# A change to a kernel

A Trainium2 kernel in raw Bass. Each change is traced through the code before it is run; then its result is given, and at the end why.

## The inputs

From the reference program:

~~~python
D_MODEL = 1024
BATCH = 1
SEQ = 256
DEPTH = 1
D_MIX = D_MODEL
D_ATTN = D_MIX // 2
HEAD_DIM_ATTN = 64
N_HEADS_ATTN = D_ATTN // HEAD_DIM_ATTN
D_MLSTM = D_MIX - D_ATTN
HEAD_DIM_MLSTM = 128
N_HEADS_MLSTM = D_MLSTM // HEAD_DIM_MLSTM
IN_SPLITS = (D_ATTN, 2 * D_ATTN, 3 * D_ATTN, 3 * D_ATTN + D_MLSTM, 3 * D_ATTN + 2 * D_MLSTM,
             3 * D_ATTN + 3 * D_MLSTM, 3 * D_ATTN + 3 * D_MLSTM + N_HEADS_MLSTM)
D_IN = 3 * D_ATTN + 3 * D_MLSTM + 2 * N_HEADS_MLSTM
DILATED_BRANCHES = ((128, 1), (512, 4), (2048, 16))
MAX_WINDOW = 2048
Q_BLOCK = 128
CONV_K = 4
MLSTM_CHUNK = 64
N_EXPERTS = 32
TOP_K = 4
D_FF = D_MODEL
SWIGLU_LIMIT = 7.0
SWIGLU_ALPHA = 1.702
EXPERT_BLOCK = 128
EPS = 1e-6
kernel_name = 'hybrid_dilated_attn_mlstm_moe'
_drawn_inputs = setup_inputs
def setup_inputs(seed: int = 0) -> dict:
    key = jax.random.key(seed)
    ks = jax.random.split(key, 20)
    def nrm(k, shape, scale):
        return scale * jax.random.normal(k, shape, jnp.float32)
    L = DEPTH
    return {
        'x': nrm(ks[0], (BATCH, SEQ, D_MODEL), 1.0),
        'norm1_g': 1.0 + nrm(ks[1], (L, D_MODEL), 0.1),
        'w_in': nrm(ks[2], (L, D_MODEL, D_IN), D_MODEL ** -0.5),
        'q_norm_g': 1.0 + nrm(ks[3], (L, HEAD_DIM_ATTN), 0.1),
        'k_norm_g': 1.0 + nrm(ks[4], (L, HEAD_DIM_ATTN), 0.1),
        'conv_w': nrm(ks[5], (L, CONV_K, D_MLSTM), CONV_K ** -0.5),
        'conv_b': nrm(ks[6], (L, D_MLSTM), 0.02),
        'w_mq': nrm(ks[7], (L, N_HEADS_MLSTM, HEAD_DIM_MLSTM, HEAD_DIM_MLSTM), HEAD_DIM_MLSTM ** -0.5),
        'w_mk': nrm(ks[8], (L, N_HEADS_MLSTM, HEAD_DIM_MLSTM, HEAD_DIM_MLSTM), HEAD_DIM_MLSTM ** -0.5),
        'b_igate': nrm(ks[9], (L, N_HEADS_MLSTM), 0.1),
        'b_fgate': jnp.linspace(3.0, 6.0, N_HEADS_MLSTM)[None, :] + nrm(ks[10], (L, N_HEADS_MLSTM), 0.1),
        'mh_norm_g': 1.0 + nrm(ks[11], (L, N_HEADS_MLSTM, HEAD_DIM_MLSTM), 0.1),
        'w_out': nrm(ks[12], (L, D_MIX, D_MODEL), D_MIX ** -0.5),
        'norm2_g': 1.0 + nrm(ks[13], (L, D_MODEL), 0.1),
        'w_router': nrm(ks[14], (L, D_MODEL, N_EXPERTS), D_MODEL ** -0.5),
        'b_router': nrm(ks[15], (L, N_EXPERTS), 0.01),
        'w_gate_up': nrm(ks[16], (L, N_EXPERTS, D_MODEL, 2 * D_FF), D_MODEL ** -0.5),
        'b_gate_up': nrm(ks[17], (L, N_EXPERTS, 2 * D_FF), 0.02),
        'w_down': nrm(ks[18], (L, N_EXPERTS, D_FF, D_MODEL), D_FF ** -0.5),
        'b_down': nrm(ks[19], (L, N_EXPERTS, D_MODEL), 0.02),
    }
def setup_inputs(seed=0):
    import zlib
    import numpy as np
    out = dict(_drawn_inputs(seed))
    spreads = {}
    factors = {'b_igate': 64.0, 'b_gate_up': 5.54, 'b_down': 6.461}
    for name, (base, spread) in spreads.items():
        noise = np.random.default_rng([zlib.crc32(name.encode()), seed]).standard_normal(out[name].shape)
        drawn = base * np.exp(spread * noise) if base else spread * noise
        out[name] = __import__('jax').numpy.asarray(drawn.astype(out[name].dtype))
    for name, factor in factors.items():
        out[name] = (out[name] * factor).astype(out[name].dtype)
    return out
~~~

## The kernel

This version passes the check below. Parts that the changes do not touch are left out, as marked.

~~~python
from contextlib import ExitStack
import numpy as np
import concourse.bass as bass
from concourse import mybir
F32 = mybir.dt.float32
BF16 = mybir.dt.bfloat16
I32 = mybir.dt.int32
U32 = mybir.dt.uint32
ALU = mybir.AluOpType
ACT = mybir.ActivationFunctionType
AX = mybir.AxisListType
P = 128
SEQ = 256
D = 1024
T = SEQ // P
KD = D // P
HALF = D // 2
BANK = 512
HA, DA = 8, 64
HM, DM = 4, 128
TAPS = 4
NE, TOPK = 32, 4
FF = D
CAP = 64
ACC = (2, 3, 4, 5)
TURN = (0, 1, 6, 7)
RUN = 2
DRUN = 4
GUN = KD // RUN
DN = KD // DRUN
KINDS = GUN + DN
PIECES = 12
PIECE = RUN * 2 * FF
LAP = 2
LAPS = 14
LAST = NE - 1 - LAP * LAPS
LOADS_A_LAP = KINDS * LAP // PIECES
TINT = (1, 0)
PAIRS = HA // 2
ROUNDS = SEQ // CAP
LIMIT, ALPHA = 7.0, 1.702
EPS = 1e-6
MASKED = -1e30
TAKEN = 1000.0
SW = P + SEQ
WINS = 4
WARM = (5, 4)
RANK = (ACC[2], 6)
ROWS_AT = (7, ACC[3])
# ... lines 50 to 59 left out
def tint(n):
    return TINT[(n - 1) % LAP]
LOAD_ORDER = [(n, k) for n in range(NE - 2) for k in range(KINDS)] + [(n, k) for n in (NE - 2, NE - 1) for k in range(GUN)] \
    + [(n, GUN + c) for n in (NE - 2, NE - 1) for c in range(DN)]
TURN_OF = {nk: i for i, nk in enumerate(LOAD_ORDER)}
def piece_of(n, k):
    return TURN_OF[n, k] % PIECES
def loads_before(n, k):
    return TURN_OF[n, k] // PIECES
IN_HALVES = (piece_of(2, 0), piece_of(2, 1), piece_of(2, GUN))
PIECE_LOADS = [len(range(s, KINDS * NE, PIECES)) + (s in IN_HALVES) for s in range(PIECES)]
def layer_kernel(nc, x, norm1_g, w_in, q_norm_g, k_norm_g, conv_w, conv_b, w_mq, w_mk, b_igate, b_fgate,
                 mh_norm_g, w_out, norm2_g, w_router, b_router, w_gate_up, b_gate_up, w_down, b_down,
                 attn_bias, out):
    with ExitStack() as ctx:
        def sb(name, shape, dt=F32):
            return ctx.enter_context(nc.sbuf_tensor(name, shape, dt))
        def sem(name):
            return ctx.enter_context(nc.semaphore(name))
        ring = sb("ring", [P, PIECES * PIECE])
        def gu_half(s):
            return ring[:, s * PIECE:(s + 1) * PIECE].rearrange("p (j n) -> p j n", j=RUN)
        def down_piece(s):
            return ring[:, s * PIECE:(s + 1) * PIECE].rearrange("p (k n) -> p k n", k=DRUN)
        win = ring[:, 0:4 * PIECE].rearrange("p (b k n) -> p b k n", b=WINS, k=KD)
        wout = [ring[:, s * PIECE:(s + 1) * PIECE].rearrange("p (k n) -> p k n", k=4) for s in (8, 10)]
# ... lines 86 to 92 left out
        PADW = SEQ + TAPS - 1
# ... lines 94 to 119 left out
        mix_flat = ring[:, 11 * PIECE + KD * SEQ:12 * PIECE]
        mix_t = mix_flat.rearrange("p (k n) -> p k n", k=KD)
        rows_i, rows_f, rows_l, rows_b, ones_r = (mix_flat[0:HM, i * SEQ:(i + 1) * SEQ] for i in range(5))
        late = sb("late", [P, 2 * BANK])
        om = late[:, :].rearrange("p (t n) -> p t n", t=T)
        bdn = late[:, 0:BANK]
        act_t = late[:, 0:BANK]
        y_sb = late[:, BANK:2 * BANK]
        xe_flat = sb("xe_t", [P, BANK])
        xe_t = xe_flat[:, :].rearrange("p (k n) -> p k n", k=KD)
        last_t = xe_flat[:, :]
        slot_i = xe_flat[:, 0:2 * CAP].bitcast(I32)
        expert_i = xe_flat[:, 2 * CAP:2 * CAP + NE].bitcast(I32)
        s_sb = sb("s_sb", [P, len(TINT), SEQ])
        gate_t = s_sb[:, 1, 0:P]
        bgu = sb("bgu", [P, BANK])
        row_of = sb("row_of", [P, CAP])
        pickg = sb("pickg", [P, T, 2 * CAP])
# ... lines 138 to 144 left out
        part_t = gate_buf[:, T * TOPK * NE:T * TOPK * NE + T * P].rearrange("p (t n) -> p t n", t=T)
        sig_buf = sb("sig_g", [P, BANK])
        sig_g = sig_buf[:, :]
        rows_a = sig_buf[0:HM, 0:SEQ]
        squares = sig_buf[:, :]
        if_parts = sig_buf[:, SEQ:2 * SEQ]
        up_buf = sb("up_c", [P, BANK])
# ... lines 152 to 155 left out
        qkg = sb("qkg", [P, 2])
        ident = sb("ident", [P, P])
        ones = sb("ones", [P, P])
        before = s_sb[:, 0, 0:P]
        slot = sb("slot", [P, 2 * CAP])
        expert_no = sb("expert_no", [P, NE])
        vec = sb("vec", [P, ROWS])
# ... lines 163 to 181 left out
        gate = sb("gate", [P, T, NE])
        pos = sb("pos", [P, T, NE])
# ... lines 184 to 186 left out
        bank = [ctx.enter_context(nc.psum_tensor(f"bank{i}", [P, BANK], F32)) for i in range(8)]
# ... lines 188 to 197 left out
        ld_bdn = sem("ld_bdn")
        ld_piece = [sem(f"ld_piece{s}") for s in range(PIECES)]
        ld_last = sem("ld_last")
        ld_bgu = sem("ld_bgu")
        pool_step = sem("pool_step")
        consts = sem("consts")
        dve_step = sem("dve_step")
# ... lines 205 to 217 left out
        z_xm = sem("z_xm")
        z_if = sem("z_if")
        z_v = sem("z_v")
        z_fill = sem("z_fill")
# ... lines 222 to 283 left out
        gates_ready = sem("gates_ready")
        ranks = sem("ranks")
        gate_turned = sem("gate_turned")
        bank6_read = sem("bank6_read")
        pmax_ready = sem("pmax_ready")
        pmax_turned = sem("pmax_turned")
        flag_ready = sem("flag_ready")
        pos_ready = sem("pos_ready")
        picked = sem("picked")
        picked_t0 = sem("picked_t0")
        gathered_q0 = sem("gathered_q0")
        xr_other = sem("xr_other")
        xe_early = sem("xe_early")
        pickg_ready = sem("pickg_ready")
        gathered = sem("gathered")
        xr_ready = sem("xr_ready")
        xr_turned = sem("xr_turned")
        xe_ready = sem("xe_ready")
        gu_used = sem("gu_used")
        gu_row_used = sem("gu_row_used")
        d_rows_used = sem("d_rows_used")
# ... lines 305 to 315 left out
        d_used = sem("d_used")
        y_spread = sem("y_spread")
# ... lines 318 to 321 left out
        BLOCKS = [0, HALF, 3 * HALF, 2 * HALF, 4 * HALF, 5 * HALF]
        def overflow(eng):
            eng.wait_ge(flag_ready, 1)
            return eng.value_load(flag[0:1, 0:1], min_val=0, max_val=1)
        block = ctx.enter_context(nc.Block())
        @block.sync
        def _(sp):
            def load_gu(e, h, s):
                sp.dma_start(gu_half(s), w_gate_up[0, e, h * RUN * P:(h + 1) * RUN * P, :].rearrange("(p j) n -> p j n", j=RUN))\
                    .then_inc(ld_piece[s], 16)
            def load_d(e, c, s, halves=False):
                rows = w_down[0, e, c * DRUN * P:(c + 1) * DRUN * P, :].rearrange("(p j) n -> p j n", j=DRUN)
                if halves:
                    sp.dma_start(down_piece(s)[:, 0:DRUN // 2, :], rows[:, 0:DRUN // 2, :]).then_inc(ld_piece[s], 16)
                    sp.dma_start(down_piece(s)[:, DRUN // 2:DRUN, :], rows[:, DRUN // 2:DRUN, :]).then_inc(ld_last, 16)
                else:
                    sp.dma_start(down_piece(s), rows).then_inc(ld_piece[s], 16)
            def load_win(b):
                sp.dma_start(win[:, b % WINS, :, :], w_in0[:, :, BLOCKS[b]:BLOCKS[b] + HALF]).then_inc(ld_win[b], 16)
# ... lines 341 to 370 left out
            for b in (4, 5):
                sp.wait_ge(z_q, 2 * (b - WINS) + 2)
                load_win(b)
            for b, used, n in ((2, z_xm, 2), (3, z_v, 2), (0, z_fill, 2)):
                sp.wait_ge(used, n)
                load_gu(0, b, b)
                if b == 2:
                    for i in range(4):
                        sp.dma_start(bgu[i * NE:(i + 1) * NE, :], b_gate_up[0, :, i * BANK:(i + 1) * BANK]).then_inc(ld_bgu, 16)
            sp.wait_ge(qkm, 4)
            load_d(0, 0, 4)
            sp.wait_ge(z_fill, 4)
            load_gu(0, 1, 1)
            sp.wait_ge(mix_a, 4)
# ... lines 385 to 392 left out
            sp.wait_ge(mix_m, HM)
            for g in range(2 * T):
                sp.dma_start(bdn[g * NE:(g + 1) * NE, :], b_down[0, :, (g % 2) * BANK:(g % 2 + 1) * BANK]).then_inc(ld_bdn, 16)
            sp.wait_ge(mixed, 4)
            load_d(1, 0, 10)
            sp.wait_ge(logit_parts, T)
            load_d(1, 1, 11)
            def free_of(base, n, k):
                at = TURN_OF[n, k] - PIECES
                m, was = LOAD_ORDER[at]
                if was >= GUN:
                    return d_used, DN * base + DN * m + was - GUN + 1
                return gu_used, GUN * base + GUN * m + was + 1
            def next_gu(base, far, n):
                for h in range(GUN):
                    used, count = free_of(base, n, h)
                    sp.wait_ge(used, count + (GUN if used is gu_used else DN) * far)
                    load_gu(far + n, h, piece_of(n, h))
            def next_d(base, far, n):
                for c in range(DN):
                    used, count = free_of(base, n, GUN + c)
                    sp.wait_ge(used, count + (GUN if used is gu_used else DN) * far)
                    load_d(far + n, c, piece_of(n, GUN + c), n == NE - 1 and c == DN - 1)
            def third(base, round_no):
                n = 2
                for h in range(2):
                    s = piece_of(n, h)
                    rows = w_gate_up[0, n, h * RUN * P:(h + 1) * RUN * P, :].rearrange("(p j) n -> p j n", j=RUN)
                    sp.wait_ge(gu_row_used, 2 * round_no + h + 1)
                    sp.dma_start(gu_half(s)[:, 0:1, :], rows[:, 0:1, :]).then_inc(ld_piece[s], 16)
                    sp.wait_ge(gu_used, GUN * base + h + 1)
                    sp.dma_start(gu_half(s)[:, 1:RUN, :], rows[:, 1:RUN, :]).then_inc(ld_piece[s], 16)
                for h in range(2, GUN):
                    sp.wait_ge(gu_used, GUN * base + h + 1)
                    load_gu(n, h, piece_of(n, h))
                s = piece_of(n, GUN)
                rows = w_down[0, n, 0:DRUN * P, :].rearrange("(p j) n -> p j n", j=DRUN)
                sp.wait_ge(d_rows_used, round_no + 1)
                sp.dma_start(down_piece(s)[:, 0:DRUN // 2, :], rows[:, 0:DRUN // 2, :]).then_inc(ld_piece[s], 16)
                sp.wait_ge(d_used, DN * base + 1)
                sp.dma_start(down_piece(s)[:, DRUN // 2:DRUN, :], rows[:, DRUN // 2:DRUN, :]).then_inc(ld_piece[s], 16)
                sp.wait_ge(d_used, DN * base + DN)
                load_d(n, 1, piece_of(n, GUN + 1))
            def weights(base, round_no):
                third(base, round_no)
                with sp.Fori(0, LAP * (LAPS - 1), LAP) as far:
                    for n in range(3, 3 + LAP):
                        next_gu(base, far, n)
                        next_d(base, far, n)
                for n in range(3 + LAP * (LAPS - 1), NE - 2):
                    next_gu(base, 0, n)
                    next_d(base, 0, n)
                next_gu(base, 0, NE - 2)
                next_gu(base, 0, NE - 1)
                next_d(base, 0, NE - 2)
                next_d(base, 0, NE - 1)
            weights(0, 0)
            more = overflow(sp)
            with sp.If(more > 0):
                with sp.Fori(1, ROUNDS) as r:
# ... lines 453 to 456 left out
                            load_gu(n, h, piece_of(n, h))
                        for c in range(DN):
                            load_d(n, c, piece_of(n, GUN + c))
                    weights(base, r)
            for t in range(T):
                for c in range(2):
                    sp.wait_ge(x_final, 2 * t + c + 1)
                    sp.dma_start(out[0, t * P:(t + 1) * P, c * BANK:(c + 1) * BANK],
                                 xres[:, t, c * BANK:(c + 1) * BANK]).then_inc(stored, 16)
            sp.wait_ge(stored, 16 * 2 * T)
        @block.gpsimd
# ... lines 468 to 498 left out
        def _(act_e):
# ... lines 500 to 650 left out
            def gathered_rows(n, dst):
                act.wait_ge(gathered, n + 1)
                act.activation(dst, bank[7][:, :], ACT.Copy).then_inc(xr_ready, 1)
            act.preload_act_table_set("sigmoid_and_others")
            act.wait_ge(gathered_q0, 1)
            act.activation(up_c[:, 0:SEQ], bank[ROWS_AT[0]][:, 0:SEQ], ACT.Copy).then_inc(xr_ready, 1)
            act.wait_ge(gate_turned, 1)
            act.activation(gate_t, bank[6][:, 0:P], ACT.Copy).then_inc(bank6_read, 1)
            def slots(n, u, src):
                act.wait_ge(slots_turned, n + 1)
                act.activation(s_sb[:, u, :], src[:, 0:SEQ], ACT.Copy).then_inc(slots_ready, 1)
            def sigmoid(n):
                act.wait_ge(gate_cut, n + 1)
                act.activation(sig_g, gate_c, ACT.Sigmoid, scale=ALPHA).then_inc(sig_ready, 1)
            def turned(n, dst, src):
                act.wait_ge(act_turned, n + 1)
                act.activation(dst, src[:, :], ACT.Copy).then_inc(act_t_ready, 1)
            def down(n, src=bank[6]):
                act.wait_ge(d_used, DN * n + DN)
                act.wait_ge(y_spread, n + 1)
                act.activation(y_sb, src[:, :], ACT.Copy).then_inc(bank6_read, 1)
            def expert(n, u):
                slots(n, u, bank[6])
                sigmoid(n)
                gathered_rows(n + 1, y_sb)
                turned(n, act_t, bank[6])
                down(n)
            def experts(base):
                expert(base, tint(0))
                with act.Fori(0, LAPS) as lap:
                    for j in range(1, 1 + LAP):
                        expert(base + LAP * lap + j, tint(j))
                for n in range(NE - LAST, NE - 2):
                    expert(base + n, tint(n))
                n = NE - 2
                slots(base + n, tint(n), bank[6])
                sigmoid(base + n)
                gathered_rows(base + n + 1, y_sb)
                turned(base + n, act_t, bank[6])
                sigmoid(base + n + 1)
                slots(base + n + 1, tint(n + 1), bank[7])
                turned(base + n + 1, last_t, bank[7])
                down(base + n)
                down(base + n + 1, bank[0])
            experts(0)
            more = overflow(act)
            with act.If(more > 0):
                with act.Fori(1, ROUNDS) as r:
# ... lines 699 to 701 left out
        def _(dve):
            steps = [0]
            def step(ins):
                steps[0] += 1
                ins.then_inc(dve_step, 1)
            def settle():
                dve.wait_ge(dve_step, steps[0])
# ... lines 709 to 896 left out
            def take_half(t, at):
                return dve.tensor_scalar(pick[:, t, :], slot[:, 0:CAP], at, rs2[:, t:t + 1], ALU.is_equal, ALU.mult)
            def take(e):
                for t in range(T):
                    ins = take_half(t, pos[:, t, bass.ds(e, 1)])
                ins.then_inc(picked, 1)
            for t in range(T):
                dve.wait_ge(ranks, t + 1)
                take_half(t, bank[RANK[t]][:, 0:1]).then_inc((picked_t0, picked)[t], 1)
            for t in range(T):
                dve.tensor_copy(pos[:, t, :], bank[RANK[t]][:, 0:NE]).then_inc(pos_ready, 1)
            dve.wait_ge(top_exp, T)
            step(dve.reciprocal(gsum[:, :], gsum[:, :]))
            settle()
# ... lines 911 to 945 left out
            def experts(base, flagged=None):
                dve.wait_ge(xr_turned, base + 1)
                if flagged:
                    gained(0, RUN).then_inc(xe_early, 1)
                    gained(RUN, 2 * RUN).then_inc(xe_ready, 1)
                    flagged()
                else:
                    gained().then_inc(xe_ready, 1)
                with dve.Fori(0, NE - 1) as e:
                    expert(e, base + e)
                expert(NE - 1, base + NE - 1, last=True)
            def any_left():
                dve.wait_ge(pos_ready, T)
                dve.tensor_reduce(pmax[:, :], pos[:, :, :], AX.XY, ALU.max).then_inc(pmax_ready, 1)
                dve.wait_ge(gates_ready, 1)
                dve.wait_ge(pmax_turned, 1)
# ... lines 962 to 966 left out
            with dve.If(more > 0):
                with dve.Fori(1, ROUNDS) as r:
                    base = r * NE
                    dve.wait_ge(pickg_ready, base)
                    dve.wait_ge(picked, base)
                    dve.tensor_scalar(pos[:, :, :], pos[:, :, :], -float(CAP), None, ALU.add).then_inc(moved, 1)
                    dve.wait_ge(moved, r)
                    dve.wait_ge(brow_used, base)
# ... lines 975 to 983 left out
        def _(pe):
# ... lines 985 to 1249 left out
            pe.matmul(bank[RANK[1]][:, 0:NE], before, mask[:, 1, :], start=False, stop=True).then_inc(ranks, 1)
            def tinted(base, lap, n):
                pe.wait_ge(gu_read, base + LAP * lap + n + 1)
                biased()
            def gather_first():
                for t in range(T):
                    pe.wait_ge((picked_t0, picked)[t], 1)
                    for q in range(2):
                        for c in range(2):
                            at = c * BANK + q * SEQ
                            mm = pe.matmul(bank[ROWS_AT[q]][c * CAP:(c + 1) * CAP, 0:SEQ], pick[:, t, :], xres[:, t, at:at + SEQ],
                                           start=(t == 0), stop=(t == T - 1), skip_group_check=True)
                        if t == T - 1:
                            mm.then_inc((gathered_q0, gathered)[q], 1)
            def gather(n):
                pe.wait_ge(picked, n + 1)
                for t in range(T):
                    for c in range(2):
                        mm = pe.matmul(bank[7][c * CAP:(c + 1) * CAP, :], pick[:, t, :], xres[:, t, c * BANK:(c + 1) * BANK],
                                       start=(t == 0), stop=(t == T - 1), skip_group_check=True)
                mm.then_inc(gathered, 1)
            def turn_rows(n, src, first=False):
                pe.wait_ge(xr_ready, n + 1)
                runs = src.rearrange("p (q m j) -> p q j m", q=2, j=RUN)
                for b in range(2 * RUN):
                    if first and b == RUN:
                        pe.wait_ge(xr_other, 1)
                    mm = pe.transpose(bank[7][:, b * P:(b + 1) * P], runs[:, b // RUN, b % RUN, :], ident[:, :])
                mm.then_inc(xr_turned, 1)
            def start_sum(t):
                if t == 0:
                    pe.wait_ge(ld_bdn, 16 * 2 * T)
                    pe.wait_ge(bank6_read, 1)
                    pe.wait_ge(x1_ready, 4)
                    pe.wait_ge(top_max, T)
                    pe.wait_ge(flag_ready, 1)
                for g in (2 * t, 2 * t + 1):
                    mm = pe.matmul(bank[ACC[g]][:, :], gate_t[g * NE:(g + 1) * NE, :],
                                   bdn[g * NE:(g + 1) * NE, :], start=True, stop=False, skip_group_check=True)
                if t == T - 1:
                    mm.then_inc(y_spread, 1)
            def spread(n, u, t, done=None):
                pe.wait_ge(bank6_read, n + 2)
                for c in range(2):
                    if done and c:
                        mm.then_inc(done, 1)
                    mm = pe.matmul(bank[ACC[2 * t + c]][:, :], s_sb[c * CAP:(c + 1) * CAP, u, t * P:(t + 1) * P],
                                   y_sb[c * CAP:(c + 1) * CAP, :], start=False, stop=False, skip_group_check=True)
                if done:
                    mm.then_inc(done, 1)
                elif t == T - 1:
                    mm.then_inc(y_spread, 1)
            def turn_gates():
                pe.wait_ge(gates_ready, 1)
                for g in range(2 * T):
                    mm = pe.matmul(bank[6][g * NE:(g + 1) * NE, 0:P], gate[:, g // 2, :], ident[:, :], start=True, stop=True,
                                   skip_group_check=True)
                mm.then_inc(gate_turned, 1)
                pe.wait_ge(pmax_ready, 1)
                pe.transpose(bank[ACC[3]][0:1, 0:P], pmax[:, :], ident[:, :]).then_inc(pmax_turned, 1)
            def gate_up(base, lap, n, round_no, first=False):
                now = base + LAP * lap + n
                if n:
                    tinted(base, lap, n)
                if first:
                    pe.wait_ge(xe_early, 1)
                else:
                    pe.wait_ge(xe_ready, now + 1)
                for k in range(KD):
                    if first and k == RUN:
                        pe.wait_ge(xe_ready, 1)
                    if first and k == 2 * RUN:
                        turn_gates()
                    s = piece_of(n, k // RUN)
                    w = gu_half(s)
                    if k % RUN == 0:
                        halves = int(n >= 2 and s in IN_HALVES)
                        pe.wait_ge(ld_piece[s], 16 * (PIECE_LOADS[s] * round_no + LOADS_A_LAP * lap + loads_before(n, k // RUN) + halves) + 16)
                    for h in range(2):
                        for c in range(2):
                            at = h * FF + c * BANK
                            mm = pe.matmul(bank[h][c * CAP:(c + 1) * CAP, :], xe_t[:, k, :], w[:, k % RUN, at:at + BANK],
                                           start=False, stop=(k == KD - 1), skip_group_check=True)
                    if n == 0 and k in (0, RUN):
                        mm.then_inc(gu_row_used, 1)
                    if k % RUN == RUN - 1:
                        mm.then_inc(gu_used, 1)
            def turn_slots(now, dst):
                pe.wait_ge(pickg_ready, now + 1)
                for t in range(T):
                    mm = pe.transpose(dst[:, t * P:(t + 1) * P], pickg[:, t, :], ident[:, :])
                mm.then_inc(slots_turned, 1)
            def turn_act(now, dst):
                pe.wait_ge(act_ready, now + 1)
                pe.wait_ge(slots_ready, now + 1)
                act_runs = up_c.rearrange("p (m j) -> p j m", j=DRUN)
                for j in range(DRUN):
                    mm = pe.transpose(dst[:, j * P:(j + 1) * P], act_runs[:, j, :], ident[:, :])
                mm.then_inc(act_turned, 1)
            def down(now, lap, n, round_no, turned, dst=bank[6], ks=range(KD)):
                pe.wait_ge(act_t_ready, now + 1)
                for k in ks:
                    s = piece_of(n, GUN + k // DRUN)
                    w = down_piece(s)
                    if k % DRUN == 0:
                        halves = int(n >= 2 and s in IN_HALVES)
                        pe.wait_ge(ld_piece[s], 16 * (PIECE_LOADS[s] * round_no + LOADS_A_LAP * lap + loads_before(n, GUN + k // DRUN) + halves) + 16)
                    if n == NE - 1 and k == KD - DRUN // 2:
                        pe.wait_ge(ld_last, 16 * round_no + 16)
                    at = (k % DRUN) * P + (k // DRUN) * CAP
                    for c in range(2):
                        mm = pe.matmul(dst[c * CAP:(c + 1) * CAP, :], turned[:, at:at + CAP], w[:, k % DRUN, c * BANK:(c + 1) * BANK],
                                       start=(k == 0), stop=(k == KD - 1), skip_group_check=True)
                    if n == 0 and k == DRUN // 2 - 1:
                        mm.then_inc(d_rows_used, 1)
                    if k % DRUN == DRUN - 1:
                        mm.then_inc(d_used, 1)
            def expert(base, lap, n, round_no, meanwhile=None):
                now = base + LAP * lap + n
                gate_up(base, lap, n, round_no, meanwhile is not None)
                pe.wait_ge(bank6_read, now + 1)
                turn_slots(now, bank[6])
                for t in range(T):
                    if meanwhile:
                        meanwhile(t)
                    else:
                        spread(now - 1, tint(n - 1 if n else NE - 1), t)
                gather(now + 1)
                turn_act(now, bank[6])
                turn_rows(now + 1, y_sb)
                down(now, lap, n, round_no, act_t)
            def last_two(base, round_no):
                n = NE - 2
                now = base + n
                gate_up(base, 0, n, round_no)
                pe.wait_ge(bank6_read, now + 1)
                turn_slots(now, bank[6])
                for t in range(T):
                    spread(now - 1, tint(n - 1), t)
                gather(now + 1)
                turn_act(now, bank[6])
                turn_rows(now + 1, y_sb)
                gate_up(base, 0, n + 1, round_no)
                turn_slots(now + 1, bank[7])
                down(now, 0, n, round_no, act_t, ks=range(DRUN))
                turn_act(now + 1, bank[7])
                down(now, 0, n, round_no, act_t, ks=range(DRUN, KD))
                down(now + 1, 0, n + 1, round_no, last_t, bank[0], range(DRUN))
                for t in range(T):
                    spread(now, tint(n), t)
                down(now + 1, 0, n + 1, round_no, last_t, bank[0], range(DRUN, KD))
            def experts(base, round_no, meanwhile=None):
                expert(base, 0, 0, round_no, meanwhile)
                with pe.Fori(0, LAPS) as lap:
                    for n in range(1, 1 + LAP):
                        expert(base, lap, n, round_no)
                for n in range(NE - LAST, NE - 2):
                    expert(base, 0, n, round_no)
                last_two(base, round_no)
            gather_first()
            turn_rows(0, up_c, first=True)
            experts(0, 0, start_sum)
            more = overflow(pe)
            with pe.If(more > 0):
                with pe.Fori(1, ROUNDS) as r:
                    pe.wait_ge(bank6_read, r * NE + 1)
                    gather(r * NE)
                    tinted(r * NE, 0, 0)
                    turn_rows(r * NE, up_c)
                    experts(r * NE, r)
                pe.wait_ge(bank6_read, ROUNDS * NE + 1)
            for t in range(T):
                spread(NE - 1, tint(NE - 1), t, acc_final)
_INS = ['x', 'norm1_g', 'w_in', 'q_norm_g', 'k_norm_g', 'conv_w', 'conv_b', 'w_mq', 'w_mk', 'b_igate', 'b_fgate',
        'mh_norm_g', 'w_out', 'norm2_g', 'w_router', 'b_router', 'w_gate_up', 'b_gate_up', 'w_down', 'b_down']
def kernel(**inputs):
# ... lines 1426 to 1430 left out
    for name, a in given:
        arrays[f"in_{name}"] = a
        args.append(nc.dram_tensor(f"in_{name}", a.shape, mybir.dt.from_np(a.dtype), kind="ExternalInput").ap())
    args.append(nc.dram_tensor("out", (1, SEQ, D), F32, kind="ExternalOutput").ap())
# ... lines 1435 to 1438 left out
~~~

## The check

Each version is built for the chip and then run in the instruction-level simulator with its race detector on. The run must end, and the outputs must be finite and agree with the reference within bounds. A version can fail by a data race, a semaphore race, a deadlock, NaN or inf, wrong values, a read of memory that it has not written, or a refusal by the build. The simulator fills memory that was never written with NaN and refuses most reads of bytes that still belong to an earlier tile.

## Change 1, to the kernel above

~~~diff
--- before.py
+++ after.py
@@ -33,7 +33,6 @@
 PIECE = RUN * 2 * FF
 LAP = 2
 LAPS = 14
-LAST = NE - 1 - LAP * LAPS
 LOADS_A_LAP = KINDS * LAP // PIECES
 TINT = (1, 0)
 PAIRS = HA // 2
@@ -66,8 +65,8 @@
     return TURN_OF[n, k] % PIECES
 def loads_before(n, k):
     return TURN_OF[n, k] // PIECES
-IN_HALVES = (piece_of(2, 0), piece_of(2, 1), piece_of(2, GUN))
-PIECE_LOADS = [len(range(s, KINDS * NE, PIECES)) + (s in IN_HALVES) for s in range(PIECES)]
+MORE_PARTS = {piece_of(2, 0): 1, piece_of(2, 1): 1, piece_of(2, GUN): 2, piece_of(2, GUN + 1): 1}
+PIECE_LOADS = [len(range(s, KINDS * NE, PIECES)) + MORE_PARTS.get(s, 0) for s in range(PIECES)]
 def layer_kernel(nc, x, norm1_g, w_in, q_norm_g, k_norm_g, conv_w, conv_b, w_mq, w_mk, b_igate, b_fgate,
                  mh_norm_g, w_out, norm2_g, w_router, b_router, w_gate_up, b_gate_up, w_down, b_down,
                  attn_bias, out):
@@ -79,6 +78,8 @@
         ring = sb("ring", [P, PIECES * PIECE])
         def gu_half(s):
             return ring[:, s * PIECE:(s + 1) * PIECE].rearrange("p (j n) -> p j n", j=RUN)
+        def gu_flat(s):
+            return ring[:, s * PIECE:(s + 1) * PIECE]
         def down_piece(s):
             return ring[:, s * PIECE:(s + 1) * PIECE].rearrange("p (k n) -> p k n", k=DRUN)
         win = ring[:, 0:4 * PIECE].rearrange("p (b k n) -> p b k n", b=WINS, k=KD)
@@ -120,8 +121,9 @@
         mix_flat = ring[:, 11 * PIECE + KD * SEQ:12 * PIECE]
         mix_t = mix_flat.rearrange("p (k n) -> p k n", k=KD)
         rows_i, rows_f, rows_l, rows_b, ones_r = (mix_flat[0:HM, i * SEQ:(i + 1) * SEQ] for i in range(5))
-        late = sb("late", [P, 2 * BANK])
-        om = late[:, :].rearrange("p (t n) -> p t n", t=T)
+        late = sb("late", [P, 3 * BANK])
+        om = late[:, 0:2 * BANK].rearrange("p (t n) -> p t n", t=T)
+        gate_row = late[:, BANK:3 * BANK]
         bdn = late[:, 0:BANK]
         act_t = late[:, 0:BANK]
         y_sb = late[:, BANK:2 * BANK]
@@ -131,7 +133,6 @@
         slot_i = xe_flat[:, 0:2 * CAP].bitcast(I32)
         expert_i = xe_flat[:, 2 * CAP:2 * CAP + NE].bitcast(I32)
         s_sb = sb("s_sb", [P, len(TINT), SEQ])
-        gate_t = s_sb[:, 1, 0:P]
         bgu = sb("bgu", [P, BANK])
         row_of = sb("row_of", [P, CAP])
         pickg = sb("pickg", [P, T, 2 * CAP])
@@ -145,6 +146,7 @@
         part_t = gate_buf[:, T * TOPK * NE:T * TOPK * NE + T * P].rearrange("p (t n) -> p t n", t=T)
         sig_buf = sb("sig_g", [P, BANK])
         sig_g = sig_buf[:, :]
+        act_t0 = sig_buf[:, :]
         rows_a = sig_buf[0:HM, 0:SEQ]
         squares = sig_buf[:, :]
         if_parts = sig_buf[:, SEQ:2 * SEQ]
@@ -156,6 +158,7 @@
         qkg = sb("qkg", [P, 2])
         ident = sb("ident", [P, P])
         ones = sb("ones", [P, P])
+        gate_t = ones[:, :]
         before = s_sb[:, 0, 0:P]
         slot = sb("slot", [P, 2 * CAP])
         expert_no = sb("expert_no", [P, NE])
@@ -198,6 +201,7 @@
         ld_bdn = sem("ld_bdn")
         ld_piece = [sem(f"ld_piece{s}") for s in range(PIECES)]
         ld_last = sem("ld_last")
+        ld_ahead = sem("ld_ahead")
         ld_bgu = sem("ld_bgu")
         pool_step = sem("pool_step")
         consts = sem("consts")
@@ -284,13 +288,12 @@
         gates_ready = sem("gates_ready")
         ranks = sem("ranks")
         gate_turned = sem("gate_turned")
+        gate_t_ready = sem("gate_t_ready")
         bank6_read = sem("bank6_read")
         pmax_ready = sem("pmax_ready")
         pmax_turned = sem("pmax_turned")
         flag_ready = sem("flag_ready")
-        pos_ready = sem("pos_ready")
         picked = sem("picked")
-        picked_t0 = sem("picked_t0")
         gathered_q0 = sem("gathered_q0")
         xr_other = sem("xr_other")
         xe_early = sem("xe_early")
@@ -371,12 +374,21 @@
             for b in (4, 5):
                 sp.wait_ge(z_q, 2 * (b - WINS) + 2)
                 load_win(b)
-            for b, used, n in ((2, z_xm, 2), (3, z_v, 2), (0, z_fill, 2)):
-                sp.wait_ge(used, n)
-                load_gu(0, b, b)
-                if b == 2:
-                    for i in range(4):
-                        sp.dma_start(bgu[i * NE:(i + 1) * NE, :], b_gate_up[0, :, i * BANK:(i + 1) * BANK]).then_inc(ld_bgu, 16)
+            def pair_rows(e, h):
+                return w_gate_up[0, e, h * RUN * P:(h + 1) * RUN * P, :].rearrange("(p j) n -> p (j n)", j=RUN)
+            def load_ahead():
+                sp.dma_start(gu_flat(GUN - 1)[:, 0:FF], pair_rows(2, GUN - 1)[:, 0:FF]).then_inc(ld_ahead, 16)
+            def load_rest(e):
+                sp.dma_start(gu_flat(GUN - 1)[:, FF:PIECE], pair_rows(e, GUN - 1)[:, FF:PIECE]).then_inc(ld_piece[GUN - 1], 16)
+            sp.wait_ge(z_xm, 2)
+            load_gu(0, 2, 2)
+            for i in range(4):
+                sp.dma_start(bgu[i * NE:(i + 1) * NE, :], b_gate_up[0, :, i * BANK:(i + 1) * BANK]).then_inc(ld_bgu, 16)
+            sp.wait_ge(z_v, 2)
+            load_rest(0)
+            load_ahead()
+            sp.wait_ge(z_fill, 2)
+            load_gu(0, 0, 0)
             sp.wait_ge(qkm, 4)
             load_d(0, 0, 4)
             sp.wait_ge(z_fill, 4)
@@ -393,6 +405,7 @@
             sp.wait_ge(mix_m, HM)
             for g in range(2 * T):
                 sp.dma_start(bdn[g * NE:(g + 1) * NE, :], b_down[0, :, (g % 2) * BANK:(g % 2 + 1) * BANK]).then_inc(ld_bdn, 16)
+            sp.dma_start(gate_row, pair_rows(0, GUN - 1)[:, 0:FF]).then_inc(ld_bdn, 16)
             sp.wait_ge(mixed, 4)
             load_d(1, 0, 10)
             sp.wait_ge(logit_parts, T)
@@ -413,7 +426,7 @@
                     used, count = free_of(base, n, GUN + c)
                     sp.wait_ge(used, count + (GUN if used is gu_used else DN) * far)
                     load_d(far + n, c, piece_of(n, GUN + c), n == NE - 1 and c == DN - 1)
-            def third(base, round_no):
+            def third(base, round_no, later):
                 n = 2
                 for h in range(2):
                     s = piece_of(n, h)
@@ -422,19 +435,25 @@
                     sp.dma_start(gu_half(s)[:, 0:1, :], rows[:, 0:1, :]).then_inc(ld_piece[s], 16)
                     sp.wait_ge(gu_used, GUN * base + h + 1)
                     sp.dma_start(gu_half(s)[:, 1:RUN, :], rows[:, 1:RUN, :]).then_inc(ld_piece[s], 16)
-                for h in range(2, GUN):
-                    sp.wait_ge(gu_used, GUN * base + h + 1)
-                    load_gu(n, h, piece_of(n, h))
-                s = piece_of(n, GUN)
-                rows = w_down[0, n, 0:DRUN * P, :].rearrange("(p j) n -> p j n", j=DRUN)
-                sp.wait_ge(d_rows_used, round_no + 1)
-                sp.dma_start(down_piece(s)[:, 0:DRUN // 2, :], rows[:, 0:DRUN // 2, :]).then_inc(ld_piece[s], 16)
-                sp.wait_ge(d_used, DN * base + 1)
-                sp.dma_start(down_piece(s)[:, DRUN // 2:DRUN, :], rows[:, DRUN // 2:DRUN, :]).then_inc(ld_piece[s], 16)
-                sp.wait_ge(d_used, DN * base + DN)
-                load_d(n, 1, piece_of(n, GUN + 1))
-            def weights(base, round_no):
-                third(base, round_no)
+                sp.wait_ge(gu_used, GUN * base + GUN - 1)
+                load_gu(n, GUN - 2, piece_of(n, GUN - 2))
+                sp.wait_ge(gu_used, GUN * base + GUN)
+                if later:
+                    load_ahead()
+                load_rest(n)
+                at = 0
+                for c, cuts in ((0, (0, 1, 2, DRUN)), (1, (0, 2, DRUN))):
+                    s = piece_of(n, GUN + c)
+                    rows = w_down[0, n, c * DRUN * P:(c + 1) * DRUN * P, :].rearrange("(p j) n -> p j n", j=DRUN)
+                    for lo, hi in zip(cuts, cuts[1:]):
+                        if hi < DRUN:
+                            at += 1
+                            sp.wait_ge(d_rows_used, 3 * round_no + at)
+                        else:
+                            sp.wait_ge(d_used, DN * base + c + 1)
+                        sp.dma_start(down_piece(s)[:, lo:hi, :], rows[:, lo:hi, :]).then_inc(ld_piece[s], 16)
+            def weights(base, round_no, later=False):
+                third(base, round_no, later)
                 with sp.Fori(0, LAP * (LAPS - 1), LAP) as far:
                     for n in range(3, 3 + LAP):
                         next_gu(base, far, n)
@@ -457,7 +476,7 @@
                             load_gu(n, h, piece_of(n, h))
                         for c in range(DN):
                             load_d(n, c, piece_of(n, GUN + c))
-                    weights(base, r)
+                    weights(base, r, True)
             for t in range(T):
                 for c in range(2):
                     sp.wait_ge(x_final, 2 * t + c + 1)
@@ -654,8 +673,6 @@
             act.preload_act_table_set("sigmoid_and_others")
             act.wait_ge(gathered_q0, 1)
             act.activation(up_c[:, 0:SEQ], bank[ROWS_AT[0]][:, 0:SEQ], ACT.Copy).then_inc(xr_ready, 1)
-            act.wait_ge(gate_turned, 1)
-            act.activation(gate_t, bank[6][:, 0:P], ACT.Copy).then_inc(bank6_read, 1)
             def slots(n, u, src):
                 act.wait_ge(slots_turned, n + 1)
                 act.activation(s_sb[:, u, :], src[:, 0:SEQ], ACT.Copy).then_inc(slots_ready, 1)
@@ -665,23 +682,28 @@
             def turned(n, dst, src):
                 act.wait_ge(act_turned, n + 1)
                 act.activation(dst, src[:, :], ACT.Copy).then_inc(act_t_ready, 1)
-            def down(n, src=bank[6]):
+            def down(n, src=bank[6], first=False):
                 act.wait_ge(d_used, DN * n + DN)
-                act.wait_ge(y_spread, n + 1)
+                if not first:
+                    act.wait_ge(y_spread, n)
                 act.activation(y_sb, src[:, :], ACT.Copy).then_inc(bank6_read, 1)
-            def expert(n, u):
+            def expert(n, u, dst=act_t, first=False):
                 slots(n, u, bank[6])
                 sigmoid(n)
                 gathered_rows(n + 1, y_sb)
-                turned(n, act_t, bank[6])
-                down(n)
-            def experts(base):
-                expert(base, tint(0))
+                turned(n, dst, bank[6])
+                down(n, first=first)
+            def gates_turned():
+                act.wait_ge(gate_turned, 1)
+                act.activation(gate_t, bank[6][:, SEQ:SEQ + P], ACT.Copy).then_inc(gate_t_ready, 1)
+            def experts(base, first=False):
+                expert(base, tint(0), act_t0, first)
+                if first:
+                    gates_turned()
+                expert(base + 1, tint(1))
                 with act.Fori(0, LAPS) as lap:
-                    for j in range(1, 1 + LAP):
+                    for j in range(2, 2 + LAP):
                         expert(base + LAP * lap + j, tint(j))
-                for n in range(NE - LAST, NE - 2):
-                    expert(base + n, tint(n))
                 n = NE - 2
                 slots(base + n, tint(n), bank[6])
                 sigmoid(base + n)
@@ -692,7 +714,7 @@
                 turned(base + n + 1, last_t, bank[7])
                 down(base + n)
                 down(base + n + 1, bank[0])
-            experts(0)
+            experts(0, True)
             more = overflow(act)
             with act.If(more > 0):
                 with act.Fori(1, ROUNDS) as r:
@@ -902,9 +924,9 @@
                 ins.then_inc(picked, 1)
             for t in range(T):
                 dve.wait_ge(ranks, t + 1)
-                take_half(t, bank[RANK[t]][:, 0:1]).then_inc((picked_t0, picked)[t], 1)
+                take_half(t, bank[RANK[t]][:, 0:1]).then_inc(picked, 1)
             for t in range(T):
-                dve.tensor_copy(pos[:, t, :], bank[RANK[t]][:, 0:NE]).then_inc(pos_ready, 1)
+                step(dve.tensor_copy(pos[:, t, :], bank[RANK[t]][:, 0:NE]))
             dve.wait_ge(top_exp, T)
             step(dve.reciprocal(gsum[:, :], gsum[:, :]))
             settle()
@@ -955,7 +977,7 @@
                     expert(e, base + e)
                 expert(NE - 1, base + NE - 1, last=True)
             def any_left():
-                dve.wait_ge(pos_ready, T)
+                settle()
                 dve.tensor_reduce(pmax[:, :], pos[:, :, :], AX.XY, ALU.max).then_inc(pmax_ready, 1)
                 dve.wait_ge(gates_ready, 1)
                 dve.wait_ge(pmax_turned, 1)
@@ -968,7 +990,7 @@
                 with dve.Fori(1, ROUNDS) as r:
                     base = r * NE
                     dve.wait_ge(pickg_ready, base)
-                    dve.wait_ge(picked, base)
+                    dve.wait_ge(picked, base + 1)
                     dve.tensor_scalar(pos[:, :, :], pos[:, :, :], -float(CAP), None, ALU.add).then_inc(moved, 1)
                     dve.wait_ge(moved, r)
                     dve.wait_ge(brow_used, base)
@@ -1253,7 +1275,7 @@
                 biased()
             def gather_first():
                 for t in range(T):
-                    pe.wait_ge((picked_t0, picked)[t], 1)
+                    pe.wait_ge(picked, t + 1)
                     for q in range(2):
                         for c in range(2):
                             at = c * BANK + q * SEQ
@@ -1262,7 +1284,7 @@
                         if t == T - 1:
                             mm.then_inc((gathered_q0, gathered)[q], 1)
             def gather(n):
-                pe.wait_ge(picked, n + 1)
+                pe.wait_ge(picked, n + 2)
                 for t in range(T):
                     for c in range(2):
                         mm = pe.matmul(bank[7][c * CAP:(c + 1) * CAP, :], pick[:, t, :], xres[:, t, c * BANK:(c + 1) * BANK],
@@ -1278,18 +1300,16 @@
                 mm.then_inc(xr_turned, 1)
             def start_sum(t):
                 if t == 0:
-                    pe.wait_ge(ld_bdn, 16 * 2 * T)
-                    pe.wait_ge(bank6_read, 1)
+                    pe.wait_ge(ld_bdn, 16 * (2 * T + 1))
+                    pe.wait_ge(gate_t_ready, 1)
                     pe.wait_ge(x1_ready, 4)
                     pe.wait_ge(top_max, T)
                     pe.wait_ge(flag_ready, 1)
                 for g in (2 * t, 2 * t + 1):
-                    mm = pe.matmul(bank[ACC[g]][:, :], gate_t[g * NE:(g + 1) * NE, :],
-                                   bdn[g * NE:(g + 1) * NE, :], start=True, stop=False, skip_group_check=True)
-                if t == T - 1:
-                    mm.then_inc(y_spread, 1)
+                    pe.matmul(bank[ACC[g]][:, :], gate_t[g * NE:(g + 1) * NE, :],
+                              bdn[g * NE:(g + 1) * NE, :], start=True, stop=False, skip_group_check=True)
             def spread(n, u, t, done=None):
-                pe.wait_ge(bank6_read, n + 2)
+                pe.wait_ge(bank6_read, n + 1)
                 for c in range(2):
                     if done and c:
                         mm.then_inc(done, 1)
@@ -1302,9 +1322,10 @@
             def turn_gates():
                 pe.wait_ge(gates_ready, 1)
                 for g in range(2 * T):
-                    mm = pe.matmul(bank[6][g * NE:(g + 1) * NE, 0:P], gate[:, g // 2, :], ident[:, :], start=True, stop=True,
+                    mm = pe.matmul(bank[6][g * NE:(g + 1) * NE, SEQ:SEQ + P], gate[:, g // 2, :], ident[:, :], start=True, stop=True,
                                    skip_group_check=True)
                 mm.then_inc(gate_turned, 1)
+            def turn_pmax():
                 pe.wait_ge(pmax_ready, 1)
                 pe.transpose(bank[ACC[3]][0:1, 0:P], pmax[:, :], ident[:, :]).then_inc(pmax_turned, 1)
             def gate_up(base, lap, n, round_no, first=False):
@@ -1319,16 +1340,22 @@
                     if first and k == RUN:
                         pe.wait_ge(xe_ready, 1)
                     if first and k == 2 * RUN:
-                        turn_gates()
+                        turn_pmax()
                     s = piece_of(n, k // RUN)
                     w = gu_half(s)
                     if k % RUN == 0:
-                        halves = int(n >= 2 and s in IN_HALVES)
-                        pe.wait_ge(ld_piece[s], 16 * (PIECE_LOADS[s] * round_no + LOADS_A_LAP * lap + loads_before(n, k // RUN) + halves) + 16)
+                        parts = MORE_PARTS.get(s, 0) if n >= 2 else 0
+                        pe.wait_ge(ld_piece[s], 16 * (PIECE_LOADS[s] * round_no + LOADS_A_LAP * lap + loads_before(n, k // RUN) + parts) + 16)
+                    apart = first and k == KD - RUN
+                    if apart:
+                        pe.wait_ge(ld_bdn, 16 * (2 * T + 1))
+                    if n == 2 and k == KD - RUN:
+                        pe.wait_ge(ld_ahead, 16 * round_no + 16)
                     for h in range(2):
                         for c in range(2):
                             at = h * FF + c * BANK
-                            mm = pe.matmul(bank[h][c * CAP:(c + 1) * CAP, :], xe_t[:, k, :], w[:, k % RUN, at:at + BANK],
+                            rows = gate_row[:, at:at + BANK] if apart and h == 0 else w[:, k % RUN, at:at + BANK]
+                            mm = pe.matmul(bank[h][c * CAP:(c + 1) * CAP, :], xe_t[:, k, :], rows,
                                            start=False, stop=(k == KD - 1), skip_group_check=True)
                     if n == 0 and k in (0, RUN):
                         mm.then_inc(gu_row_used, 1)
@@ -1352,37 +1379,54 @@
                     s = piece_of(n, GUN + k // DRUN)
                     w = down_piece(s)
                     if k % DRUN == 0:
-                        halves = int(n >= 2 and s in IN_HALVES)
-                        pe.wait_ge(ld_piece[s], 16 * (PIECE_LOADS[s] * round_no + LOADS_A_LAP * lap + loads_before(n, GUN + k // DRUN) + halves) + 16)
+                        parts = MORE_PARTS.get(s, 0) if n >= 2 else 0
+                        pe.wait_ge(ld_piece[s], 16 * (PIECE_LOADS[s] * round_no + LOADS_A_LAP * lap + loads_before(n, GUN + k // DRUN) + parts) + 16)
                     if n == NE - 1 and k == KD - DRUN // 2:
                         pe.wait_ge(ld_last, 16 * round_no + 16)
                     at = (k % DRUN) * P + (k // DRUN) * CAP
                     for c in range(2):
                         mm = pe.matmul(dst[c * CAP:(c + 1) * CAP, :], turned[:, at:at + CAP], w[:, k % DRUN, c * BANK:(c + 1) * BANK],
                                        start=(k == 0), stop=(k == KD - 1), skip_group_check=True)
-                    if n == 0 and k == DRUN // 2 - 1:
+                    if n == 0 and k in (0, 1, DRUN + 1):
                         mm.then_inc(d_rows_used, 1)
                     if k % DRUN == DRUN - 1:
                         mm.then_inc(d_used, 1)
-            def expert(base, lap, n, round_no, meanwhile=None):
+            def expert(base, lap, n, round_no):
                 now = base + LAP * lap + n
-                gate_up(base, lap, n, round_no, meanwhile is not None)
-                pe.wait_ge(bank6_read, now + 1)
+                gate_up(base, lap, n, round_no)
+                pe.wait_ge(bank6_read, now)
                 turn_slots(now, bank[6])
                 for t in range(T):
-                    if meanwhile:
-                        meanwhile(t)
-                    else:
-                        spread(now - 1, tint(n - 1 if n else NE - 1), t)
+                    spread(now - 1, tint(n - 1 if n else NE - 1), t)
                 gather(now + 1)
                 turn_act(now, bank[6])
                 turn_rows(now + 1, y_sb)
-                down(now, lap, n, round_no, act_t)
+                down(now, lap, n, round_no, act_t if n else act_t0)
+            def first_expert():
+                gate_up(0, 0, 0, 0, True)
+                turn_slots(0, bank[6])
+                gather(1)
+                turn_act(0, bank[6])
+                turn_rows(1, y_sb)
+                down(0, 0, 0, 0, act_t0)
+            def second_expert():
+                gate_up(0, 0, 1, 0)
+                pe.wait_ge(bank6_read, 1)
+                turn_slots(1, bank[6])
+                turn_gates()
+                gather(2)
+                for t in range(T):
+                    start_sum(t)
+                for t in range(T):
+                    spread(0, tint(0), t)
+                turn_act(1, bank[6])
+                turn_rows(2, y_sb)
+                down(1, 0, 1, 0, act_t)
             def last_two(base, round_no):
                 n = NE - 2
                 now = base + n
                 gate_up(base, 0, n, round_no)
-                pe.wait_ge(bank6_read, now + 1)
+                pe.wait_ge(bank6_read, now)
                 turn_slots(now, bank[6])
                 for t in range(T):
                     spread(now - 1, tint(n - 1), t)
@@ -1398,26 +1442,29 @@
                 for t in range(T):
                     spread(now, tint(n), t)
                 down(now + 1, 0, n + 1, round_no, last_t, bank[0], range(DRUN, KD))
-            def experts(base, round_no, meanwhile=None):
-                expert(base, 0, 0, round_no, meanwhile)
+            def experts(base, round_no, first=False):
+                if first:
+                    first_expert()
+                    second_expert()
+                else:
+                    expert(base, 0, 0, round_no)
+                    expert(base, 0, 1, round_no)
                 with pe.Fori(0, LAPS) as lap:
-                    for n in range(1, 1 + LAP):
+                    for n in range(2, 2 + LAP):
                         expert(base, lap, n, round_no)
-                for n in range(NE - LAST, NE - 2):
-                    expert(base, 0, n, round_no)
                 last_two(base, round_no)
             gather_first()
             turn_rows(0, up_c, first=True)
-            experts(0, 0, start_sum)
+            experts(0, 0, True)
             more = overflow(pe)
             with pe.If(more > 0):
                 with pe.Fori(1, ROUNDS) as r:
-                    pe.wait_ge(bank6_read, r * NE + 1)
+                    pe.wait_ge(bank6_read, r * NE)
                     gather(r * NE)
                     tinted(r * NE, 0, 0)
                     turn_rows(r * NE, up_c)
                     experts(r * NE, r)
-                pe.wait_ge(bank6_read, ROUNDS * NE + 1)
+                pe.wait_ge(bank6_read, ROUNDS * NE)
             for t in range(T):
                 spread(NE - 1, tint(NE - 1), t, acc_final)
 _INS = ['x', 'norm1_g', 'w_in', 'q_norm_g', 'k_norm_g', 'conv_w', 'conv_b', 'w_mq', 'w_mk', 'b_igate', 'b_fgate',
~~~

### Trace

1. Hunks in order.
 - `LAST` goes. `IN_HALVES` becomes `MORE_PARTS`, which feeds `PIECE_LOADS`.
 - `gu_flat` is added. `late` grows to 3*BANK, and `gate_row` is `late[:, BANK:3*BANK]`.
 - `gate_t` moves from `s_sb` to `ones`. `act_t0` aliases `sig_buf`.
 - `ld_ahead` and `gate_t_ready` are new semaphores. `pos_ready` and `picked_t0` go.
 - SP: `load_rest`, `load_ahead`, an extra `ld_bdn` load, and a finer split of expert 2's down pieces.
 - ACT: `bank6_read` loses its gate copy, `y_spread` shifts by one, and `gates_turned` runs between experts 0 and 1.
 - DVE: `picked` counts two for the first expert, and `pos` is settled through `dve_step`.
 - PE: `turn_gates` moves to bank 6 columns 256:384 in expert 1, `turn_pmax` is split off, `first_expert` and `second_expert` are added, and the laps start at n=2.

2. Piece counts. GUN=4, DN=2, KINDS=6. The pieces of expert 2 are 0..5, so `MORE_PARTS` is {0:1, 1:1, 4:2, 5:1}. In `third`, pieces 0 and 1 get two loads each, 2 gets one, and 3 gets one on `ld_piece[3]` plus one on `ld_ahead`. Piece 4 gets three (cuts 0,1,2,4) and piece 5 two. Expert 2 waits on piece 4 for 16*(1+2)+16=64, which is one old load plus three. For lap 13, n=3, expert 29 uses pieces 6..11, with loads_before 1 plus lap 13, plus one: 15 loads. Expert 31's first gate piece is 4: loads_before 15 plus 2 plus 1 is 18, and `PIECE_LOADS[4]` is 18. The counts agree.

3. Row releases. `d_rows_used` rises at k=0, 1 and 5, three per round; SP waits 3r+1, 3r+2 and 3r+3 before replacing row 0, row 1, and rows 0:2 of the second piece. Each replaced row has been read by then. The remaining rows wait for `d_used` DN*base+1 and DN*base+2, as they need.

4. Does the early load of expert 2 into piece 3 hit expert 0's reads? Columns 0:FF of the flat piece are j=0 of the gate half. At k=6 with `apart`, h=0 reads `gate_row`, h=1 reads FF:2FF, and k=7 reads the j=1 row. None touches 0:FF. Later rounds call `load_ahead` only after `gu_used >= GUN*base+GUN`. Expert 2 waits for `ld_ahead` 16*r+16.

5. `gate_row` overlaps `om`'s second half and `y_sb`. It is loaded after `mix_m >= HM`; the increments of `mix_m` are in lines left out, so whether om's t=1 half is finished there cannot be shown. PE waits `ld_bdn` 80, five loads, before reading. The first `y_sb` write, `gathered_rows(1, y_sb)`, needs `gathered >= 2`, which comes from `gather(1)`, issued after `gate_up`. The Trainium skill's TensorE page states that matmuls complete in program order, so those reads are finished.

6. `act_t0` over `sig_g`. ACT writes it after `act_turned >= 1`, which follows `act_ready`, hence the DVE product (its body is left out). `sigmoid(1)` overwrites it only after ACT's own `down(0)` has waited `d_used >= 2`, when PE has finished reading. `act_t` overlaps `bdn`, but `turned(1, act_t)` needs `act_turned` 2, after `start_sum` on PE.

7. `gate_t` over `ones`. Written after `gate_turned`. Readers of `ones` on PE before that are complete; a later reader could sit in `expert` or `biased`, partly left out. Space: 2 KiB of growth; the total cannot be formed.

8. Shifted counts. ACT's `down(n)` makes `bank6_read` n+1; PE's expert waits `now`, and `spread(n)` waits n+1. The first round ends at 32, and overflow waits r*NE. `y_spread` after `spread(n)` is n+1, and `down(n)` waits n. In `last_two`, `down(31)` waits 31, supplied by `spread(30)`. `picked` is 2 after the first expert, and `gather(1)` waits 3. All line up.

9. Bank 6 in expert 1. `turn_slots(1)` fills 0:256, then `turn_gates` fills 256:384. ACT is held at `gate_turned` before `slots(1)`, so its reads of the bank start after both writers. `turn_act(1)` waits `slots_ready` 2, which follows both copies on ACT. The first bank 6 write, `turn_slots(0)`, comes after PE's `pmax_ready` wait, and `pmax` follows the settled `pos` copies, so RANK[1]'s reads are over. `gates_turned` needs `turn_gates`, which needs only `gates_ready`; `start_sum`'s `gate_t_ready` wait is met by ACT without waiting on `start_sum`. No cycle shows.

10. `y_sb` in expert 1: is expert 0's result still there when `spread(0)` reads it? ACT's order is `gathered_rows(1, y_sb)`, `turned(0)`, `down(0)` writing y0 into `y_sb` with `bank6_read` at 1, `gates_turned`, `slots(1)`, `sigmoid(1)`, `gathered_rows(2, y_sb)`. The last has one wait, `act.wait_ge(gathered, n + 1)` with n=2, so 3.

 PE's order in `second_expert` is `turn_slots(1)`, `turn_gates()`, `gather(2)`, then `start_sum(t)` twice, then `spread(0, tint(0), t)` twice. The last matmul of `gather(2)` brings `gathered` to 3. `spread(0)`'s four matmuls read `y_sb` only after four more matmuls and the waits of `start_sum`.

 Compare `expert` and `last_two`: there both `spread` calls stand before `gather(now + 1)`, so `gathered` carries the release of `y_sb`. Here the order is inverted.

11. Can another ACT wait hold the overwrite? `slots(1)` needs `slots_turned` 2, met before `gather(2)`. `sigmoid(1)` needs `gate_cut` 2, the DVE's clipping of bank 0 after `gate_up(1)`; nothing printed ties that to `spread(0)`. `y_spread` is waited only in `down(1)`, later than the overwrite. So ACT may copy bank 7 into `y_sb` while PE is at `start_sum` or `spread(0)`. Nothing orders the write with the read, on SBUF columns 512:1024 of `late`; if the copy wins, expert 0's output is replaced by gathered rows, giving wrong sums.

12. Weighing. The race in steps 10 and 11 lies on the path that every run takes, in round 0, and the race detector reports it before any output comparison. The unseen lines of steps 5 and 7 and the space total remain uncertain but show no fault. The forecast is a data race on `y_sb` between ACT's `gathered_rows(2, y_sb)` and PE's `spread(0)`.

Verdict before the run: it fails with a data race (chance of passing: 4 in 100).

### Result

The version failed with a data race.

~~~text
RaceCondition: Single-core race (core 0)
WRITE(late) without proper synchronization with prior op READ(late) which is PE instruction #468, but this WRITE is only synchronized with PE instructions through #461.
Prior Instruction I-2169 :  PE Matmult wait:S[bank6_read]>=1 out=[dt.float32@bank4_set:[[512, 128], [1, 512]]] in=[dt.float32@late_set+512:[[1536, 64], [1, 512]], dt.float32@s_sb_set+128:[[512, 64], [1, 128]]] start_tensor_calc=False stop_tensor_calc=False tile_size=(64, 128) tile_position=(0, 0) 
Current Instruction I-865 : ACT Activation wait:S[gathered]>=3 out=[dt.float32@late_set+512:[[1536, 128], [1, 512]]] in=[dt.float32@bank7_set:[[512, 128], [1, 512]], 0, 1, 0] func=ActivationFunctionType.Copy  update:S[xr_ready]++1
~~~

## Trying a fix

Steps 10 and 11 found it: PE instruction #468 is the matmul of `spread(0)` reading `late` from column 512, and I-865 is `gathered_rows(2, y_sb)`. A repair must put `spread(0)` before the `gather(2)` that brings `gathered` to 3, as `expert` does.

~~~diff
--- before.py
+++ after.py
@@ -1415,9 +1415,9 @@
                 turn_slots(1, bank[6])
                 turn_gates()
+                for t in range(T):
+                    start_sum(t)
+                for t in range(T):
+                    spread(0, tint(0), t)
                 gather(2)
-                for t in range(T):
-                    start_sum(t)
-                for t in range(T):
-                    spread(0, tint(0), t)
                 turn_act(1, bank[6])
                 turn_rows(2, y_sb)
~~~

The third increment of `gathered` now follows all four reads of `y_sb`, so the copy is ordered behind them. No cycle shows: `start_sum` needs only `gates_turned`, the flag and loads, and `spread(0)` needs `bank6_read` 1, all reached without `gather(2)`. No count or space total moves. The remaining risk is a fault that the race hid, most likely a later reader of `ones` in left-out lines, since `gate_t` now replaces its contents. Chance of passing: 85 in 100.

The patched version passed the check.

The pass confirms that putting `gather(2)` behind `spread(0)` cures the race; a chip did not run it. It gives up issuing that gather before the waits of `start_sum`. "A repair must put" is too strong: ACT waiting for `y_spread` 1 before `gathered_rows(2, y_sb)` would also order the write. "`start_sum` needs only" is false: it also waits for `x1_ready` 4 and `top_max` T. The worry about `ones` guessed at left-out lines.

## Why change 1 failed

The code gives the rule: the increment that frees a buffer for another engine has to come after every read of its old contents that no other wait ahead of the overwrite covers. Before the change `spread` stood ahead of `gather(now + 1)`, and TensorE matmuls complete in program order, so `gathered` covered the reads too. A chip would be exposed: the Trainium skill's overview says engines synchronize only through semaphores. Whether ACT actually wins there is not run.

The trace in hindsight. The forecast was right, by the right cause. Step 10 decided it, by comparing the order of `gather(2)` and `spread(0)` with `expert`; step 11 ruled out the other ACT waits.

Step 8 is false in "`picked` is 2 after the first expert": the two increments come from `take_half` before the experts, and `first_expert` itself waits for 3 in `gather(1)`. Step 2 is wrong for round 0 in placing the `ld_ahead` load in `third`: `weights(0, 0)` leaves `later` false, so that load is the earlier `load_ahead()` call; its counts hold.

Steps 5, 6 and 7 rested partly on left-out lines (`mix_m`, the DVE product, later readers of `ones`), and step 7 left the space total open. The patched version leaves those buffers as they were and passes, which settles these doubts for the simulator and the build only.

To carry over. When a change reorders matmuls around one that signals another engine, list each buffer that engine overwrites on that signal and check that every PE read of its old contents is still issued before the signalling matmul, or that another wait ahead of the overwrite covers that read.
